# A change to a kernel

A Trainium2 kernel in raw Bass. Each change is traced through the code before it is run; then its result is given, and at the end why.

## The inputs

From the reference program:

~~~python
D_MODEL = 1024
BATCH = 1
SEQ = 512
DEPTH = 1
N_META = 16
EPS = 1e-6
D_FF = 2816
MLA_HEADS = 8
MLA_Q_RANK = 256
MLA_KV_RANK = 128
MLA_NOPE = 64
MLA_ROPE = 32
MLA_V = 64
ROPE_THETA = 10000.0
Q_BLOCK = 128
GDN_HEADS = 8
GDN_DK = 64
GDN_DV = 64
CONV_K = 4
CHUNK = 64
SPLITS = (MLA_Q_RANK, MLA_KV_RANK, MLA_ROPE,
          GDN_HEADS * GDN_DK, GDN_HEADS * GDN_DK, GDN_HEADS * GDN_DV,
          GDN_HEADS, GDN_HEADS, GDN_HEADS * GDN_DV,
          D_MODEL, D_MODEL)
D_IN = sum(SPLITS)
GDN_CONV_CH = 2 * GDN_HEADS * GDN_DK + GDN_HEADS * GDN_DV
HEAD_DIM = 64
D_MIX = D_MODEL
A_HEADS = D_MIX // 2 // HEAD_DIM
A_KV = A_HEADS // 4
B_HEADS = D_MIX // 2 // HEAD_DIM
B_KV = B_HEADS // 4
D_A = A_HEADS * HEAD_DIM
D_B = B_HEADS * HEAD_DIM
KV_A = A_KV * HEAD_DIM
KV_B = B_KV * HEAD_DIM
N_HEADS_TOTAL = A_HEADS + B_HEADS
SWA_WINDOW = 128
ATTN_BLOCK = 128
CMP_LEN = 32
CMP_STRIDE = 16
CMP_HIDDEN = 256
SEL_LEN = 64
SEL_TOPK = 16
NSA_WINDOW = 512
NSA_Q_CHUNK = 32
def setup_inputs(seed=0):
    out = dict(first_inputs(seed))
    for name, value in second_inputs(seed + 1).items():
        if name != "x":
            out[name + "_2"] = value
    return out
def setup_inputs(seed=0):
    import zlib
    import numpy as np
    out = dict(_drawn_inputs(seed))
    spreads = {}
    factors = {'ffn1_norm': 5.821,
     'mix_norm': 4.563,
     'q_norm': 8.0,
     'kv_norm': 8.0,
     'gdn_norm': 7.908,
     'ffn2_norm': 7.483,
     'final_norm': 2.902,
     'b_ada_2': 8.0,
     'norm_gain_2': 5.818,
     'b_nsa_gate_2': 8.0,
     'q_gain_a_2': 8.0,
     'k_gain_a_2': 8.0,
     'sinks_2': 49.783,
     'q_gain_b_2': 8.0,
     'k_gain_cmp_2': 8.0,
     'k_gain_sel_2': 8.0,
     'k_gain_win_2': 8.0,
     'cmp_pos_k_2': 8.0,
     'cmp_pos_v_2': 3.282,
     'w_cmp_k1_2': 5.766,
     'w_cmp_k2_2': 5.322,
     'rel_bias_2': 4.322}
    for name, (base, spread) in spreads.items():
        noise = np.random.default_rng([zlib.crc32(name.encode()), seed]).standard_normal(out[name].shape)
        drawn = base * np.exp(spread * noise) if base else spread * noise
        out[name] = __import__('jax').numpy.asarray(drawn.astype(out[name].dtype))
    for name, factor in factors.items():
        out[name] = (out[name] * factor).astype(out[name].dtype)
    return out
~~~

## The kernel

This version passes the check below. Parts that the changes do not touch are left out, as marked.

~~~python
import math
from contextlib import ExitStack
import numpy as np
import concourse.bass as bass
from concourse import mybir
P = 128
D_MODEL, SEQ, N_META, D_FF = 1024, 512, 16, 2816
EPS = 1e-6
KD = D_MODEL // P
T1 = N_META + SEQ
HT = T1 // 2
NH = 8
FJ = D_FF // P
FH = FJ // 2
QT = SEQ // P
CH = 64
NCH = (T1 + 48) // CH
PAD = NCH * CH - T1
NU = 4 * NCH
UB = 6
NB = NU // UB
SIDE = 3
LEVELS = 6
NCMP = 31
NEG = -1.0e30
SLOT = 2048
# ... lines 27 to 35 left out
for _name, _c, _ in STREAM:
# ... lines 37 to 49 left out
TABS = {}
# ... lines 51 to 55 left out
    TABS[_name] = _n
    _n += _c
NTAB = _n
GROUPS = 4 + 3 * QT
def build(nc, io):
# ... lines 61 to 63 left out
    def sem(name):
        return ctx.enter_context(nc.semaphore(name))
# ... lines 66 to 80 left out
    WHI_AT = top[0]
    WHI = place("WHI", [P, 2, SLOT], f32r)
    WLO_AT = top[0] + 4 * SLOT
    WLO = place("WLO", [P, 2, SLOT], f32r)
    TAB = place("TAB", [P, NTAB])
# ... lines 86 to 91 left out
    NSINK = place("NSINK", [P, NH])
# ... lines 93 to 96 left out
    def region(start, *items):
        off, out = start, []
        for name, shape, dtype in items:
            out.append(at(name, shape, dtype, off))
            off += size(shape)
            assert off <= 229344, (name, off)
        return out + [off]
# ... lines 104 to 107 left out
    RSTD, SQ, _ = region(a_u, ("RSTD", [P, T1], f32), ("SQ", [P, KD, T1], f32))
    _, _, GH, GL, TANH, SILU, GF, ADA, SILUC, JUNK, SILUT, _ = region(
# ... lines 110 to 113 left out
    GHS, GLS, _ = region(a_u + size([P, T1]) + size([P, 48]), ("GHS", [P, FH, SEQ], f32r), ("GLS", [P, FH, SEQ], f32r))
    REV = TAB[0:16, TABS["oh"]:TABS["oh"] + 383]
    NROW = NCH * CH
    PR, CT, CTT, CHI, CLO, CF, a_w1 = region(
        a_u, ("PR", [P, 4, T1], f32), ("CT", [P, 2, T1], f32), ("CTT", [P, 2, T1], f32),
        ("CHI", [P, 3, T1], f32r), ("CLO", [P, 3, T1], f32r), ("CF", [P, 3, T1], f32))
    RQ, RK, _ = region(a_u + 8 * size([P, T1]) + size([P, 3, T1]), ("RQ", [P, T1], f32), ("RK", [P, T1], f32))
    ROT, a_rot = region(a_u + 4 * size([P, T1]), ("ROT", [P, 4, SEQ], f32))
    KROT = PR
    QH, KH, a_qk = region(arena, ("QH", [96, NH, SEQ], f32), ("KH", [96, NH, T1], f32))
    assert a_qk <= a_u
    VM, PB1, PTS1, PTM, PM, ZERO, DSB1, OTF1, NM1, RS1, RI1, NMF1, a_at1 = region(
        a_qk, ("VM", [P, 5, SEQ], f32), ("PB1", [P, 2, 2, T1], f32), ("PTS1", [P, 2, 2, SEQ], f32),
        ("PTM", [P, P], f32), ("PM", [P, 2, NH, N_META], f32), ("ZERO", [P, P], f32r), ("DSB1", [P, SEQ], f32), ("OTF1", [P, SEQ], f32),
        ("NM1", [P, 4 * NH], f32), ("RS1", [P, 4 * NH], f32), ("RI1", [P, 4 * NH], f32),
        ("NMF1", [P, 4 * NH], f32))
    CHM, _ = region(a_qk, ("CHM", [P, 2, P], f32r))
    RW, GPA, a_rw = region(a_at1, ("RW", [P, 3, NROW], f32), ("GPA", [P, 5, NU], f32))
    a_ot = arena + 74752
    assert a_rw <= a_ot and a_w1 <= a_ot and a_rot <= a_at1
    OTH, OTL, a_tr = region(a_ot, ("OTH", [P, 4, SEQ], f32r), ("OTL", [P, 4, SEQ], f32r))
    GSQ, _ = region(a_tr - size([P, 8, T1]), ("GSQ", [P, 8, T1], f32))
    TR, a_prc = region(a_tr, ("TR", [40, 4, NROW], f32))
    EU, _ = region(a_tr, ("EU", U3, f32))
    PRC, GPB, _ = region(a_prc, ("PRC", [P, 12, NROW], f32), ("GPB", [P, NU], f32))
    CT1 = TAB[:, TABS["cos"]:TABS["cos"] + 2 * T1].rearrange("p (a b) -> p a b", a=2)
    GB, IT, VB, SV, SE, a_se = region(
        arena, ("GB", U3, f32), ("IT", U3, f32), ("VB", U3, f32), ("SV", [P, 2, 4, CH], f32),
        ("SE", [P, 4, CH], f32))
    assert a_se <= a_qk
    IX, QX, a_qx = region(WHI_AT + 4 * SLOT, ("IX", U3, f32), ("QX", U3, f32))
    assert a_qx <= WLO_AT + 4 * SEQ
    VTANH, _ = region(arena + 2 * size(U3), ("VTANH", [P, 4, T1], f32))
    KDEC, TTT, KBG, TB, UMB, AB, a_ab = region(
        a_qk, ("KDEC", U3, f32), ("TTT", U3, f32), ("KBG", U3, f32), ("TB", [P, SIDE, UB, CH], f32),
        ("UMB", [P, SIDE, UB, CH], f32), ("AB", [P, SIDE, UB, CH], f32))
    assert a_ab <= a_ot
    VN, _ = region(a_qk + 3 * size(U3), ("VN", [P, 2, 4, CH], f32))
    UL2, UH2, _ = region(a_prc + 12 * size([P, NROW]) - 2 * size([P, KD, SEQ]), ("UL2", [P, KD, SEQ], f32r),
                         ("UH2", [P, KD, SEQ], f32r))
    GOH, GOL, OSQ, OR, ZT, _ = region(
# ... lines 155 to 162 left out
    W1K, _ = region(a_v + 13 * size([P, SEQ]), ("W1K", [P, 16, 256], f32))
    W1V, _ = region(a_oc - size([P, QT, SEQ]) - size([P, 16, 256]), ("W1V", [P, 16, 256], f32))
    XP, _ = region(a_oc - size([P, QT, SEQ]), ("XP", [P, 2, 16, 64], f32))
    HTN, HCT, _ = region(a_oc, ("HTN", [P, 256], f32), ("HCT", [P, 256], f32))
    CPT, _ = region(a_oc, ("CPT", [NCMP, 2, NH, P], f32))
# ... lines 168 to 171 left out
    KSQ, KRS, _ = region(a_psq, ("KSQ", [P, 32], f32), ("KRS", [P, 32], f32))
    PSQ, PRS = (TAB[:, TABS[x]:TABS[x] + 2 * SEQ].rearrange("p (a b) -> p a b", a=2) for x in ("cos", "lvl"))
    CPB, _ = region(a_v, ("CPB", [P, 4 * NH, NCMP], f32))
    YH, YL, _ = region(arena, ("YH", [P, KD, SEQ], f32r), ("YL", [P, KD, SEQ], f32r))
    PB2, PTS2, NM2, RS2, RI2, NMF, _ = region(
        a_oc, ("PB2", [P, 2, 2, SEQ], f32), ("PTS2", [P, 2, 2, SEQ], f32), ("NM2", [P, 12 * NH], f32),
        ("RS2", [P, 12 * NH], f32), ("RI2", [P, 12 * NH], f32), ("NMF", [P, 2, 16], f32))
    OB, YF, _ = region(a_v, ("OB", [P, SEQ], f32), ("YF", [P, SEQ], f32))
    DSB = KEEP[:, 0:SEQ]
    PS = ctx.enter_context(nc.psum_tensor("PS", [P, 8, 512], f32))
# ... lines 182 to 190 left out
    def units(t, b):
        return t[:, b * UB:(b + 1) * UB, :]
    def over(ap, n):
        return ap.unsqueeze(1).to_broadcast([P, n, CH])
    def along(ap, n, w=CH):
        return ap.unsqueeze(2).to_broadcast([P, n, w])
# ... lines 197 to 234 left out
    pt_ps, pt_rdy, pv_done = sem("probs_t_in_psum"), sem("probs_t_ready"), sem("values_done")
    o_free, gn_rdy, gf_rdy = sem("o_psum_free"), sem("gate_normed"), sem("hidden_ready")
    ot_f, ot_hi, ot_lo, sink_e = sem("o_t_ready"), sem("o_t_hi"), sem("o_t_lo"), sem("sink_exp_ready")
    cv_m, cv_c, cv_t, cv_s = sem("conv_taps_added"), sem("conv_done"), sem("conv_tanh"), sem("conv_silu")
# ... lines 239 to 241 left out
    eu_a, it_a, vt_ps, vb_rdy = (sem(x) for x in (
        "k_exponentials_ready", "qk_exponentials_ready", "v_t_in_psum", "v_units_ready"))
    gp_ps, gp_ev, gp_x = sem("per_token_in_psum"), sem("per_token_read"), sem("per_token_exp")
    pr_ps, pr_rdy = sem("products_in_psum"), sem("products_ready")
    um_rdy, a_ps, ab_rdy, d_ps, t_rdy = (sem(x) for x in (
        "masked_ready", "a_in_psum", "a_ready", "update_in_psum", "inverse_updated"))
    uw_ps, u_rdy, w_rdy = sem("uw_in_psum"), sem("u_ready"), sem("w_ready")
# ... lines 249 to 260 left out
        "compress_tokens", "compress_tanh", "compress_transposed", "compress_hidden"))
    kc_ps, kc_f, kc_sq, kc_ss, kc_r, kc_rdy = (sem(x) for x in (
        "cmp_kv_psum", "cmp_kv_copied", "cmp_k_squared", "cmp_k_summed", "cmp_k_rstd", "cmp_k_ready"))
    cs_ps, cs_z, cs_e, cs_p, ct_ps, ct_ev, co_ps, co_rdy = (sem(x) for x in (
        "cmp_scores", "cmp_shifted", "cmp_exp", "cmp_probs", "cmp_probs_t", "cmp_probs_t_ready",
# ... lines 266 to 272 stand in the diff
    pc_rdy1, ri_rdy, den_ps, den_rdy, ob_rdy, far_rdy = (sem(x) for x in (
        "pair_probs_copied_1", "factors_ready", "factors_t_psum", "factors_t_ready", "branch_sum_ready",
        "far_min_ready"))
    U0, I0, G0 = 4 * NH, 4 * QT, QT
    class Chain:
# ... lines 278 to 290 left out
        after = chunk_width(ORDER[at_ + 1], 0) if at_ + 1 < len(ORDER) else 0
# ... lines 292 to 336 left out
    def head_pairs():
        out = []
        for qi in range(QT):
            for b, kind in enumerate(("A", "sel", "win")):
                for j in range(4):
                    first = max(qi - 1, 0) if kind == "A" else 0
                    w = P * (qi + 1 - first)
                    out.append(dict(qi=qi, b=b, kind=kind, j=j, first=first, w=w, near=min(w, 2 * P),
                                    group=3 * qi + b, last=j == 3))
        return out
    PAIRS = head_pairs()
    LATENT = [dict(g=g, qi=QT - 1 - g, j=j, w=P * (QT - g), n=N_META + P * (QT - g), last=j == 3)
# ... lines 349 to 359 left out
    def _(sp):
        sp.dma_start(COL[:, :], io["cols"]).then_inc(col_ld, 16)
# ... lines 362 to 365 left out
        sp.dma_start(TAB[:, 0:TABS["cos"]], io["tabs"][:, 0:TABS["cos"]]).then_inc(ones_ld, 16)
        def load(name):
            def body(n, j, turn, slot, nxt):
# ... lines 369 to 374 left out
                src = io[name][j] if name != "mg" else io["mg"][j, :, 0:w]
                sp.dma_start(RAW[:, slot, 0:w], src).then_inc(raw_ld[slot], 16)
                if isinstance(n, int) and n == 1:
                    sp.dma_start(RELB[:, :], io["rel"]).then_inc(tab_ld, 16)
                    sp.dma_start(TAB[:, TABS["cos"]:], io["tabs"][:, TABS["cos"]:]).then_inc(tab_ld, 16)
            return body
        def spread_rows():
            sp.wait_ge(gt_d, 6)
            sp.dma_start(io["rows"][0], RW[B8, 0, :]).then_inc(row_st, 16)
            sp.dma_start(io["rows"][1], RW[A8, 1, :]).then_inc(row_st, 16)
# ... lines 385 to 390 left out
                                 bass.AP(io["rows"].tensor, (NH * i + p) * NROW, [[0, CH], [2 * NROW, 4], [1, NROW]]))\
# ... lines 392 to 407 left out
    def _(pool):
# ... lines 409 to 416 left out
        G2, G1 = nc.gpsimd.tensor_tensor, nc.gpsimd.tensor_scalar
        pool.wait_ge(rot_rdy, 1)
        for h in (2, 6, 3, 7):
            rows = slice(32 * (h % 4), 32 * (h % 4) + 32)
            G2(QH[CH:96, h, :], ROT[rows, h // 4, :], ROT[rows, 2 + h // 4, :], ALU.add).then_inc(px_d, 1)
# ... lines 422 to 430 left out
        for b in range(NB):
            G2(units(EU, b), units(EU, b), decay(b), ALU.subtract).then_inc(px_d, 1)
        for b in range(NB):
            pool.wait_ge(px_d, 5 + b)
            G1(units(EU, b), units(EU, b), 16.0, None, ALU.min).then_inc(px_d, 1)
        pool.wait_ge(kn_ps, 9)
        for b in range(NB):
            G2(units(IX, b), units(QX, b), decay(b), ALU.subtract).then_inc(px_d, 1)
        for b in range(NB):
            pool.wait_ge(px_d, 17 + b)
            G1(units(IX, b), units(IX, b), 16.0, None, ALU.min).then_inc(px_d, 1)
        for b in range(NB):
            pool.wait_ge(px_d, 23 + b)
            G2(units(IX, b), units(IX, b), over(tab("mlater", 0, CH), UB), ALU.add).then_inc(px_d, 1)
        pool.wait_ge(cv_t, 12)
        for t in range(4):
            G2(VTANH[:, t, :], VTANH[:, t, :], PRC[:, 8 + t, PAD:], ALU.mult).then_inc(px_d, 1)
# ... lines 448 to 453 stand in the diff
        pool.dma_start(W2C[:, :, :, :], io["w2"]).then_inc(w1_ld, 16)
        pool.wait_ge(rev_st, 32)
        pool.wait_ge(hc_ps, 1)
        pool.dma_start(DT[:, :, :], bass.AP(io["rev"].tensor, 127, [[383, P], [P * 384, 16], [1, 256]]))\
# ... lines 458 to 461 left out
    def _(pe):
        mm = nc.tensor.matmul
        def mm3(out, slot, c, hi, lo, first, last, w=P):
            mm(out, WHI[:, slot, c:c + w], hi, start=first, stop=False)
# ... lines 466 to 612 left out
        def per_token(part):
            if part == 0:
                pe.wait_ge(gt_d, 6)
                pe.wait_ge(kv_rdy, 11)
                for m in range(5):
                    w = min(P, NROW - P * m)
                    mm(PS[0:w, 7, 24 * m:24 * m + 24].rearrange("c (i h) -> c i h", i=3), RW[:, 0, P * m:P * m + w],
                       IDENT[:, 32:P].rearrange("p (i c) -> p i c", i=3)[:, :, 0:NH], start=True, stop=True)
            else:
                for t in range(4):
                    last = mm(PS[:, 7, P + NCH * t:P + NCH * (t + 1)],
                              TAB[R8, TABS["sel"] + t * P:TABS["sel"] + (t + 1) * P],
                              RW[R8, 2, CH - 1:NROW:CH], start=True, stop=True)
                last.then_inc(gp_ps, 1)
# ... lines 627 to 657 stand in the diff
                if i < n:
                    x, s = LATENT[i], i % 2
                    if i == WIDE:
                        pe.wait_ge(exp_rdy, 2 * WIDE - 1)
                    elif i > WIDE:
# ... lines 663 to 684 left out
                if 0 <= i - 2 < n:
                    x, s = LATENT[i - 2], i % 2
                    for p in range(2):
# ... lines 688 to 696 left out
                        if p == 0 and x["last"]:
                            pe.wait_ge(gp_ev, 2)
                            if x["g"]:
                                pe.wait_ge(den_rdy, x["g"])
# ... lines 701 to 704 left out
                if 0 <= i - 3 < n:
# ... lines 706 to 708 left out
                    if x["j"] == 0 and x["g"]:
                        pe.wait_ge(o_free, x["g"])
# ... lines 711 to 723 left out
                    last.then_inc(pv_done, 1)
# ... lines 725 to 733 left out
        def pair_attention():
            n = len(PAIRS)
            for i in range(n + 3):
# ... lines 737 to 761 left out
                if 0 <= i - 2 < n and PAIRS[i - 2]["last"]:
                    g = PAIRS[i - 2]["group"]
                    pe.wait_ge(ri_rdy, G0 + g + 1)
                    if g:
                        pe.wait_ge(den_rdy, G0 + g)
# ... lines 767 to 771 left out
                if 0 <= i - 3 < n:
# ... lines 773 to 775 left out
                    if x["j"] == 0 and x["group"]:
                        pe.wait_ge(o_free, G0 + x["group"])
                    tiles_ = x["w"] // P
                    for t in range(tiles_):
                        for p in range(2):
                            rows = slice(CH * p, CH * (p + 1))
                            v = VT[:, x["first"] + t, P * x["b"] + CH * p:P * x["b"] + CH * (p + 1)]
                            last = mm(PS[rows, 6, P * x["j"]:P * (x["j"] + 1)], v,
                                      PTS2[:, s, p, t * P:(t + 1) * P], start=t == 0, stop=t == tiles_ - 1)
                    last.then_inc(pv_done, 1)
# ... lines 786 to 788 left out
        pe.wait_ge(px_d, 4)
        latent_attention()
        def un(t, u, p):
            return t[CH * p:CH * (p + 1), u, :]
        pe.wait_ge(pt_rdy, len(LATENT))
# ... lines 794 to 806 stand in the diff
                for x in range(SIDE):
                    i = SIDE * (LEVELS * g + lv) + x
                    pe.wait_ge(um_rdy, i + 1)
# ... lines 810 to 841 stand in the diff
                pe.wait_ge(t_rdy, SIDE * (LEVELS * (g + 1) - 1) + x + 1)
# ... lines 843 to 854 stand in the diff
        for n in range(NCH):
            pe.wait_ge(st_rdy, n + 1)
            def tiles(t, p, a):
                return slice(CH * p, CH * (p + 1)), t * NCH + n, slice(CH * a, CH * (a + 1))
            for t in range(4):
                for p in range(2):
                    rows, u, _ = tiles(t, p, 0)
                    last = mm(PS[rows, 0, t * CH:(t + 1) * CH], KBG[rows, u, :],
# ... lines 863 to 865 left out
            if n < NCH - 1:
                for t in range(4):
                    for p in range(2):
                        rows, u, _ = tiles(t, p, 0)
# ... lines 870 to 874 left out
            for t in range(4):
                for p in range(2):
                    rows, u, _ = tiles(t, p, 0)
# ... lines 878 to 1053 left out
    def _(act):
# ... lines 1055 to 1133 left out
        def conv_tanh(c):
            for t in (2 * c - 4, 2 * c - 3):
                act.wait_ge(cv_c, t + 1)
                if t >= 2:
                    act.wait_ge(cv_s, t - 1)
                A(CTT[:, t % 2, :], CT[:, t % 2, :], ACT.Tanh, scale=0.5).then_inc(cv_t, 1)
        def conv_squares(c):
            t = 2 * c - 4
            act.wait_ge(cv_s, t + 2)
# ... lines 1143 to 1192 left out
        for i, rows in enumerate((R8, A8)):
            A(RW[R8, i, PAD:].rearrange("p (b n) -> p b n", b=2), PS[rows, 4:6, 0:HT], ACT.Ln,
              bias=CST[rows, 4 + i:5 + i], scale=64.0 if i == 0 else 1.0).then_inc(l_r, 1)
        chain(A(CST[:, 3:4], EPS_AP, ACT.Exp))
        copy_query(2, 0)
# ... lines 1198 to 1204 stand in the diff
            last.then_inc(kd_rdy, 1)
        def latent_attention():
            n = len(LATENT)
            for i in range(n + 4):
                if 0 <= i - 1 < n:
                    x = LATENT[i - 1]
                    act.wait_ge(exp_rdy, 2 * i)
                    A(PM[:, x["g"] % 2, x["j"]:NH:4, :], PB1[:, (i - 1) % 2, :, 0:N_META], ACT.Copy)
                if 0 <= i - 2 < n:
                    w, s = LATENT[i - 2]["w"], i % 2
                    act.wait_ge(pt_ps, 2 * (i - 2) + 1)
                    if i >= 4:
                        act.wait_ge(pv_done, i - 3)
# ... lines 1218 to 1234 left out
                if 0 <= i - 2 < n and LATENT[i - 2]["last"]:
                    g = LATENT[i - 2]["g"]
                    act.wait_ge(den_ps, g + 1)
                    if g:
                        act.wait_ge(o_free, g)
                    A(DSB1[:, :], PS[:, 7, :], ACT.Copy).then_inc(den_rdy, 1)
# ... lines 1241 to 1246 left out
                if i == 6:
                    act.wait_ge(gt_d, 8)
                    A(GPB[:, :], GPA[:, 3, :], ACT.Exp).then_inc(gp_x, 1)
                    A(GPA[:, 1:3, :], GPA[:, 1:3, :], ACT.Exp).then_inc(gp_x, 1)
                    A(GPA[:, 4, :], GPA[:, 4, :], ACT.Exp).then_inc(gp_x, 1)
                if 7 <= i < 7 + NB:
                    b = i - 7
                    act.wait_ge(px_d, 11 + b)
                    A(units(EU, b), units(EU, b), ACT.Exp).then_inc(eu_a, 1)
                if 11 <= i < 11 + NB:
                    b = i - 11
                    act.wait_ge(px_d, 29 + b)
                    A(units(IX, b), units(IX, b), ACT.Exp).then_inc(it_a, 1)
                if 0 <= i - 4 < n and LATENT[i - 4]["last"]:
                    qi = LATENT[i - 4]["qi"]
                    act.wait_ge(ot_f, LATENT[i - 4]["g"] + 1)
                    A(OTH[:, 0:4, P * qi:P * (qi + 1)], OTF1[:, :].rearrange("p (f q) -> p f q", f=4),
                      ACT.Copy).then_inc(ot_hi, 1)
        def pair_attention():
            n = len(PAIRS)
            ys = 0
            for i in range(n + 5):
                if 0 <= i - 2 < n:
                    w = PAIRS[i - 2]["w"]
                    act.wait_ge(pt_ps, U0 + 2 * (i - 2) + 1)
                    if i >= 4:
                        act.wait_ge(pv_done, I0 + i - 3)
                    A(PTS2[:, i % 2, 0, 0:w], PS[:, 4, 0:w], ACT.Copy).then_inc(pt_rdy, 1)
                if 0 <= i - 2 < n and PAIRS[i - 2]["last"]:
                    g = PAIRS[i - 2]["group"]
                    act.wait_ge(den_ps, G0 + g + 1)
                    if g:
                        act.wait_ge(o_free, G0 + g)
                    A(DSB, PS[:, 7, :], ACT.Copy).then_inc(den_rdy, 1)
# ... lines 1281 to 1305 left out
        for g in range(NB // SIDE):
            for lv in range(1, LEVELS):
                for x in range(SIDE):
                    act.wait_ge(a_ps, SIDE * (LEVELS * g + lv) + x + 1)
                    if lv > 1 or g:
                        act.wait_ge(d_ps, SIDE * ((LEVELS - 1) * g + lv - 2) + x + 1)
# ... lines 1312 to 1314 left out
                if k < KD:
                    if k == 0:
                        act.wait_ge(vt_ps, NB)
# ... lines 1318 to 1457 left out
    def _(dve):
        V = nc.vector
        chain = Chain(dve, dve_chain)
        TT, STT, TS = V.tensor_tensor, V.scalar_tensor_tensor, V.tensor_scalar
# ... lines 1462 to 1557 left out
        for i in range(2):
# ... lines 1559 to 1561 left out
            TT(first_half(WLO, i), first_half(RAW, i), first_half(WHI, i).bitcast(f32), ALU.subtract).then_inc(lo_rdy, 1)
# ... lines 1563 to 1601 left out
        def conv_tap(t, d, y):
            x, w, e = PRC[:, t, PAD:], col("conv", 4 * t + d), 3 - d
            if d == 3:
                if t >= 2:
                    dve.wait_ge(cv_s, t - 1)
# ... lines 1607 to 1626 left out
        def conv_silu(c):
            for t in (2 * c - 4, 2 * c - 3):
                dve.wait_ge(cv_t, t + 1)
                dve.wait_ge(cv_c, t + 1)
                STT(PRC[:, t, PAD:], CTT[:, t % 2, :], 1.0, CT[:, t % 2, :], ALU.add, ALU.mult)\
                    .then_inc(cv_s, 1)
# ... lines 1633 to 1650 left out
        def gate_sums():
            V.tensor_tensor_scan(RW[R8, 2, :], TR[R8, 3, :], TR[R8, 2, :], 0.0, ALU.mult, ALU.add)\
                .then_inc(gt_d, 1)
            V.tensor_copy(RW[A8, 0, :], TR[R8, 1, :]).then_inc(dve_chain, 1)
            chain.n += 1
        def gate_exponents():
            dve.wait_ge(gt_d, 5)
            dve.wait_ge(l_r, 2)
            STT(RW[A8, 1, :], RW[R8, 0, :], -0.5, RW[R8, 2, :], ALU.mult, ALU.add).then_inc(dve_chain, 1)
            TT(TR[R8, 2, :], RW[R8, 2, :], TR[R8, 1, :], ALU.subtract).then_inc(dve_chain, 1)
            chain.n += 2
            dve.wait_ge(dve_chain, chain.n)
            chain(STT(RW[B8, 0, :], RW[R8, 1, :], -0.5, TR[R8, 2, :], ALU.mult, ALU.add))
            STT(RW[R8, 0, :], RW[R8, 1, :], 0.5, RW[R8, 2, :], ALU.mult, ALU.add).then_inc(gt_d, 1)
        def gate_columns():
            dve.wait_ge(gp_ps, 1)
# ... lines 1667 to 1674 stand in the diff
            TS(GPA[:, 1, :], GPA[:, 1, :], -1.0, -math.log(2.0), ALU.mult, ALU.add).then_inc(gt_d, 1)
            TT(GPA[:, 4, :], GPA[:, 3, :], GPA[:, 0, :], ALU.subtract).then_inc(gt_d, 1)
        def with_conv(n, j, turn, slot, nxt):
            into(n, j, turn, slot, nxt)
            chain.n += 1
# ... lines 1680 to 1683 left out
            if j == 7:
                dve.wait_ge(c_lo, 1)
                V.memset(RW[:, 0:2, :], 0.0).then_inc(gt_d, 1)
# ... lines 1687 to 1695 left out
            if j == 5:
                dve.wait_ge(c_hi, 1)
                TT(CLO[:, :, :], CF[:, :, :], CHI[:, :, :].bitcast(f32), ALU.subtract).then_inc(c_lo, 1)
# ... lines 1699 to 1719 left out
        dve.wait_ge(cv_s, 8)
# ... lines 1721 to 1744 left out
        def value_tile(t):
# ... lines 1746 to 1748 left out
            else:
                dve.wait_ge(kn_ps, 9)
                TT(VM[:, 0, :].rearrange("r (j p d) -> r p j d", j=4, p=2),
                   PS[:, 4, 0:SEQ].rearrange("r (p j d) -> r p j d", p=2, j=4),
                   tab("hm", 0, NH).rearrange("r (p j) -> r p j", p=2).unsqueeze(3).to_broadcast([P, 2, 4, CH]),
                   ALU.mult).then_inc(kv_rdy, 1)
        def delta_products(b):
            if b == 0:
                dve.wait_ge(gp_x, 3)
                dve.wait_ge(eu_a, NB)
                dve.wait_ge(it_a, NB)
# ... lines 1760 to 1781 stand in the diff
                if i < n:
                    x, s = LATENT[i], i % 2
                    w = x["n"]
                    def minima(p):
                        c = 2 * i + p
# ... lines 1787 to 1820 left out
                if 0 <= i - 2 < n:
                    w = LATENT[i - 2]["w"]
                    dve.wait_ge(pt_ps, 2 * (i - 2) + 2)
                    if i >= 4:
                        dve.wait_ge(pv_done, i - 3)
                    V.tensor_copy(PTS1[:, i % 2, 1, 0:w], PS[:, 5, 0:w]).then_inc(pc_rdy1, 1)
                value_taps(i)
                if 0 <= i - 5 < n and LATENT[i - 5]["last"]:
                    qi = LATENT[i - 5]["qi"]
                    sl = slice(P * qi, P * (qi + 1))
# ... lines 1831 to 1838 stand in the diff
                    dve.wait_ge(den_rdy, g + 1)
                    TT(OTF1[:, :], PS[:, 6, :], DSB1[:, :], ALU.mult).then_inc(o_free, 1)
                    dve.wait_ge(o_free, g + 1)
                    dve.sem_inc(ot_f, 1)
        def pair_attention():
# ... lines 1844 to 1847 left out
            for i in range(n + 6):
                if i < n:
# ... lines 1850 to 1857 left out
                    for p in range(2):
# ... lines 1859 to 1861 left out
                        first = NSINK[:, h:h + 1] if x["kind"] == "A" else NMF[:, p, fars - 1:fars] if w > near else 3.0e38
# ... lines 1863 to 1889 left out
                if 0 <= i - 2 < n:
                    w = PAIRS[i - 2]["w"]
                    dve.wait_ge(pt_ps, U0 + 2 * (i - 2) + 2)
                    if i >= 4:
                        dve.wait_ge(pv_done, I0 + i - 3)
                    V.tensor_copy(PTS2[:, i % 2, 1, 0:w], PS[:, 5, 0:w]).then_inc(pc_rdy1, 1)
                if 0 <= i - 5 < n and PAIRS[i - 5]["last"] and PAIRS[i - 5]["kind"] != "sel":
# ... lines 1897 to 1900 left out
                    TT(YL[:, f:f + 4, sl], tiles4(YF[:, :]), YH[:, f:f + 4, sl].bitcast(f32), ALU.subtract)\
                        .then_inc(ot_lo, 1)
                if 0 <= i - 3 < n and PAIRS[i - 3]["last"]:
                    x = PAIRS[i - 3]
                    g, qi = x["group"], x["qi"]
                    dve.wait_ge(pv_done, I0 + i - 2)
                    dve.wait_ge(den_rdy, G0 + g + 1)
                    if x["kind"] == "win":
                        TT(YF[:, :], PS[:, 6, :], DSB, ALU.mult).then_inc(o_free, 1)
                        dve.wait_ge(o_free, G0 + g + 1)
                        TT(OB[:, :], OB[:, :], YF[:, :], ALU.add).then_inc(ob_rdy, 1)
                    else:
                        TT(OB[:, :], PS[:, 6, :], DSB, ALU.mult).then_inc(o_free, 1)
                        dve.wait_ge(o_free, G0 + g + 1)
# ... lines 1915 to 1917 left out
                    else:
                        if x["kind"] == "win":
                            dve.wait_ge(ob_rdy, 2 * qi + 2)
                        ys += 1
                        f0 = 13 if x["kind"] == "A" else 17
# ... lines 1923 to 1961 stand in the diff
                    dve.wait_ge(gq_rdy, 1)
                    TT(pair_rows(GB)[:, lv - 1, :], PRC[:, lv - 1, :], pair_rows(GB)[:, lv - 1, :], ALU.mult)
                for x in range(SIDE):
                    b = SIDE * g + x
                    dve.wait_ge(d_ps, SIDE * ((LEVELS - 1) * g + lv - 1) + x + 1)
                    dve.wait_ge(t_rdy, SIDE * (LEVELS * g + lv - 1) + x + 1)
                    def bank(k):
                        return PS[:, 2 * x + k, 0:UB * CH].rearrange("p (r c) -> p r c", c=CH)
# ... lines 1970 to 1977 stand in the diff
                V.tensor_copy(units(VB, b), PS[:, 2 * x, 0:UB * CH].rearrange("p (r c) -> p r c", c=CH))\
                    .then_inc(u_rdy, 1)
        chain(V.memset(SV[:, 0, :, :], 0.0))
        dve.sem_inc(st_rdy, 1)
        for n in range(NCH):
            ws = PS[:, 0, 0:4 * CH].rearrange("p (t c) -> p t c", c=CH)
            sa = PS[:, 1, 0:4 * CH].rearrange("p (t c) -> p t c", c=CH)
            if n < NCH - 1:
                egl = GPB[:, :].rearrange("p (t n) -> p t n", n=NCH)[:, :, n:n + 1].to_broadcast([P, 4, CH])
# ... lines 1987 to 1990 left out
            TT(VN[:, n % 2, :, :], chunk_of(VB, n), ws, ALU.subtract).then_inc(vn_rdy, 1)
# ... lines 1992 to 2000 left out
        dve.wait_ge(o_ev, NCH)
# ... lines 2002 to 2012 left out
        def delta_low(c):
            sl = slice(2 * c, 2 * c + 2)
            dve.wait_ge(goh_rdy, c + 1)
            TT(GOL[:, sl, :], OR[:, sl, :], GOH[:, sl, :].bitcast(f32), ALU.subtract).then_inc(gol_rdy, 1)
# ... lines 2017 to 2061 left out
        def shifted_low(k):
            dve.wait_ge(uh_rdy, KD * ROUND[5] + k + 1)
            STT(ULS[:, k, :], SQ[:, k, tokens], MOD[:, k:k + 1], UHS[:, k, :].bitcast(f32), ALU.add,
                ALU.subtract).then_inc(ul_rdy, 1)
# ... lines 2066 to 2344 left out
def program(nc, shapes):
    io = {n: nc.dram_tensor("in_" + n, s, mybir.dt.float32, kind="ExternalInput").ap()
          for n, s in shapes.items()}
    io["rev"] = nc.dram_tensor("rev", [16, P, 384], mybir.dt.float32).ap()
    io["rows"] = nc.dram_tensor("rows", [2, NH, NCH * CH], mybir.dt.float32).ap()
    io["rev0"] = nc.dram_tensor("rev0", [16], mybir.dt.float32).ap()
    io["out"] = nc.dram_tensor("out", [KD, P, SEQ], mybir.dt.float32, kind="ExternalOutput").ap()
# ... lines 2352 to 2361 left out
~~~

## The check

Each version is built for the chip and then run in the instruction-level simulator with its race detector on. The run must end, and the outputs must be finite and agree with the reference within bounds. A version can fail by a data race, a semaphore race, a deadlock, NaN or inf, wrong values, a read of memory that it has not written, or a refusal by the build. The simulator fills memory that was never written with NaN and refuses most reads of bytes that still belong to an earlier tile.

## Change 1, to the kernel above

~~~diff
--- before.py
+++ after.py
@@ -266,7 +266,7 @@
         "cmp_o_psum", "cmp_o_ready"))
     out_st, cs_n = sem("out_stored"), sem("cmp_probs_scaled")
     sink_s, se_rdy = sem("sink_shifted"), sem("state_decayed")
-    kd_rdy = sem("decayed_keys_ready")
+    kd_rdy, kb_rdy = sem("decayed_keys_ready"), sem("scaled_keys_ready")
     kv_rdy, row_st, kx_ld, qx_ld, px_d = (sem(x) for x in (
         "key_or_value_copied", "gate_rows_stored", "k_rows_spread",
         "q_rows_spread", "exponents_shifted"))
@@ -448,6 +448,15 @@
         for t in range(4):
             pool.wait_ge(px_d, 35 + t)
             G2(PRC[:, 8 + t, PAD:], PRC[:, 8 + t, PAD:], VTANH[:, t, :], ALU.add).then_inc(cv_s, 1)
+        LVL = TAB[:, TABS["lvl"]:TABS["lvl"] + LEVELS * CH].rearrange("p (l c) -> p l c", c=CH)
+        for i in range(NB * LEVELS):
+            g, lv, x = i // (SIDE * LEVELS), i // SIDE % LEVELS, i % SIDE
+            if lv == 0:
+                pool.wait_ge(pr_rdy, SIDE * g + x + 1)
+            if i >= SIDE:
+                pool.wait_ge(a_ps, i - SIDE + 1)
+            G2(UMB[:, x, :, :], units(EU, SIDE * g + x), LVL[:, lv:lv + 1, :].to_broadcast([P, UB, CH]), ALU.mult)\
+                .then_inc(um_rdy, 1)
         pool.wait_ge(ss_done, TURN[5])
         pool.dma_start(W1V[:, :, :], io["w1v"]).then_inc(w1_ld, 16)
         pool.dma_start(W1K[:, :, :], io["w1k"]).then_inc(w1_ld, 16)
@@ -627,31 +636,51 @@
         def cvu(group, u, p):
             t, n = divmod(u, NCH)
             return PRC[CH * p:CH * (p + 1), 4 * group + t, n * CH:(n + 1) * CH]
+        def turned(group, u, bank, r):
+            for p in range(2):
+                last = mm(PS[CH - CH * p:P - CH * p, bank, r * CH:(r + 1) * CH], cvu(group, u, p),
+                          TAB[CH * p:CH * (p + 1), TABS["i64"]:TABS["i64"] + CH], start=True, stop=True)
+            return last
+        def turned_keys(b, r):
+            if r == 0 and b == 0:
+                pe.wait_ge(den_rdy, QT)
+            elif r == 0 and b == 1:
+                pe.wait_ge(o_free, QT)
+            elif r == 0:
+                pe.wait_ge(kb_rdy, (1, 2, 4, 5)[b - 2])
+            turned(1, b * UB + r, 7 if b in (0, 2) else 6, r)
+        def turned_values(b, r):
+            if r == 0 and b == 0:
+                pe.wait_ge(cv_s, 12)
+                pe.wait_ge(kb_rdy, 3)
+            elif r == 0 and b == 3:
+                pe.wait_ge(kb_rdy, 6)
+            elif r == 0:
+                pe.wait_ge(vb_rdy, (1, 2, 0, 3, 4)[b - 1])
+            last = turned(2, b * UB + r, 6 if b in (3, 5) else 7, r)
+            if r == UB - 1:
+                last.then_inc(vt_ps, 1)
+        def across(b, k):
+            if b == 1 and k < UB:
+                turned_keys(0, k)
+            elif b == 2:
+                turned_keys(1 + k // UB, k % UB)
+            elif b >= 3 and k < UB:
+                turned_keys(b, k)
+            elif b >= 3:
+                turned_values(b - 3, k - UB)
         def qk_products(b):
             for r in range(UB):
                 u = b * UB + r
-                for p in range(2):
-                    rows = slice(CH * p, CH * (p + 1))
-                    def bank(i):
-                        return PS[rows, 3 * (b % 2) + i, r * CH:(r + 1) * CH]
-                    i64 = TAB[rows, TABS["i64"]:TABS["i64"] + CH]
-                    mm(bank(0), cvu(1, u, p), cvu(1, u, p), start=True, stop=True)
-                    mm(bank(1), cvu(1, u, p), cvu(0, u, p), start=True, stop=True)
-                    last = mm(bank(2), cvu(1, u, p), i64, start=True, stop=True)
+                for k in range(max(3 * (r - 2), 0), 3 * max(r - 1, 0)):
+                    across(b, k)
+                for i in range(3):
+                    for p in range(2):
+                        rows = slice(CH * p, CH * (p + 1))
+                        last = mm(PS[rows, 3 * (b % 2) + i, r * CH:(r + 1) * CH], cvu(1, u, p),
+                                  (cvu(1, u, p), cvu(0, u, p), TAB[rows, TABS["i64"]:TABS["i64"] + CH])[i],
+                                  start=True, stop=True)
             last.then_inc(pr_ps, 1)
-        def v_transposes(b):
-            if b == 0:
-                pe.wait_ge(cv_s, 12)
-                pe.wait_ge(o_free, QT)
-            if b >= 2:
-                pe.wait_ge(vb_rdy, b - 1)
-            for r in range(UB):
-                u = b * UB + r
-                for p in range(2):
-                    rows = slice(CH * p, CH * (p + 1))
-                    last = mm(PS[rows, 6 + b % 2, r * CH:(r + 1) * CH], cvu(2, u, p),
-                              TAB[rows, TABS["i64"]:TABS["i64"] + CH], start=True, stop=True)
-            last.then_inc(vt_ps, 1)
         def latent_attention():
             n = len(LATENT)
             for i in range(n + 3):
@@ -794,13 +823,10 @@
         pe.wait_ge(pc_rdy1, len(LATENT))
         for b in range(1, NB):
             if b >= 2:
-                pe.wait_ge(pr_rdy, 2 * (b - 1))
+                pe.wait_ge(pr_rdy, b - 1)
                 pe.wait_ge(kd_rdy, b - 1)
             qk_products(b)
-            if b >= NB - 3:
-                for v in range(2):
-                    v_transposes(2 * (b - NB + 3) + v)
-        pe.wait_ge(pr_rdy, 2 * (NB - 1))
+        pe.wait_ge(pr_rdy, NB - 1)
         pe.wait_ge(kd_rdy, NB - 1)
         for g in range(NB // SIDE):
             for lv in range(LEVELS):
@@ -810,32 +836,43 @@
                     if lv == 0:
                         if g:
                             pe.wait_ge(u_rdy, SIDE * (g - 1) + x + 1)
-                        elif x == 2:
-                            pe.wait_ge(pr_rdy, 2 * NB)
+                            pe.wait_ge(w_rdy, SIDE * (g - 1) + x + 1)
+                        elif x == 1:
+                            pe.wait_ge(pr_rdy, NB)
                             pe.wait_ge(kd_rdy, NB)
                     else:
                         pe.wait_ge(t_rdy, i - SIDE + 1)
                     for r in range(UB):
+                        cols = slice(r * CH, (r + 1) * CH)
+                        if lv == 0:
+                            for p in range(2):
+                                rows = slice(CH * p, CH * (p + 1))
+                                mm(PS[rows, 2 * x, cols], UMB[rows, x, r, :],
+                                   TAB[rows, TABS["i64"]:TABS["i64"] + CH], start=True, stop=True)
                         for p in range(2):
                             rows = slice(CH * p, CH * (p + 1))
-                            last = mm(PS[rows, 2 * x, r * CH:(r + 1) * CH], UMB[rows, x, r, :],
-                                      TAB[rows, TABS["i64"]:TABS["i64"] + CH] if lv == 0 else
-                                      TB[rows, x, r, :], start=True, stop=True)
+                            last = mm(PS[CH - CH * p:P - CH * p, 2 * x + 1 if lv == 0 else 2 * x, cols],
+                                      TAB[rows, TABS["i64"]:TABS["i64"] + CH] if lv == 0 else UMB[rows, x, r, :],
+                                      UMB[rows, x, r, :] if lv == 0 else TB[rows, x, r, :], start=True, stop=True)
                     last.then_inc(a_ps, 1)
+                if g == 0 and lv < 2:
+                    for b in ((3, 4), (5,))[lv]:
+                        for r in range(UB):
+                            turned_values(b, r)
                 for x in range(SIDE if lv else 0):
                     b = SIDE * g + x
                     pe.wait_ge(ab_rdy, SIDE * ((LEVELS - 1) * g + lv - 1) + x + 1)
-                    if lv == 1 and g:
-                        pe.wait_ge(w_rdy, b - SIDE + 1)
                     for r in range(UB):
                         u = b * UB + r
+                        cols = slice(r * CH, (r + 1) * CH)
+                        if lv < LEVELS - 1:
+                            for p in range(2):
+                                mm(PS[CH * p:CH * (p + 1), 2 * x, cols], un(TTT, u, 1 - p),
+                                   AB[CH - CH * p:P - CH * p, x, r, :], start=True, stop=True)
                         for p in range(2):
-                            rows = slice(CH * p, CH * (p + 1))
-                            if lv < LEVELS - 1:
-                                mm(PS[rows, 2 * x, r * CH:(r + 1) * CH], un(TTT, u, p),
-                                   AB[rows, x, r, :], start=True, stop=True)
-                            last = mm(PS[rows, 2 * x + 1, r * CH:(r + 1) * CH], AB[rows, x, r, :],
-                                      un(TTT, u, p), start=True, stop=True)
+                            other = slice(CH - CH * p, P - CH * p)
+                            last = mm(PS[other, 2 * x + 1, cols], AB[other, x, r, :], un(TTT, u, 1 - p),
+                                      start=True, stop=True)
                     last.then_inc(d_ps, 1)
             for x in range(SIDE):
                 b = SIDE * g + x
@@ -843,12 +880,13 @@
                 pe.wait_ge(vb_rdy, b + 1)
                 for r in range(UB):
                     u = b * UB + r
+                    cols = slice(r * CH, (r + 1) * CH)
                     for p in range(2):
-                        rows = slice(CH * p, CH * (p + 1))
-                        mm(PS[rows, 2 * x, r * CH:(r + 1) * CH], un(TTT, u, p), un(VB, u, p),
+                        mm(PS[CH * p:CH * (p + 1), 2 * x, cols], un(TTT, u, 1 - p), un(VB, u, 1 - p),
                            start=True, stop=True)
-                        last = mm(PS[rows, 2 * x + 1, r * CH:(r + 1) * CH], un(KBG, u, p),
-                                  un(TTT, u, p), start=True, stop=True)
+                    for p in range(2):
+                        last = mm(PS[CH * p:CH * (p + 1), 2 * x + 1, cols], un(KBG, u, 1 - p), un(TTT, u, 1 - p),
+                                  start=True, stop=True)
                 last.then_inc(uw_ps, 1)
         pe.wait_ge(u_rdy, NB)
         pe.wait_ge(w_rdy, NB)
@@ -1198,7 +1236,9 @@
         copy_query(3, 1)
         copy_key(4, 2, 2)
         def decayed_keys(b):
-            act.wait_ge(pr_rdy, 2 * b + 1 if b else 2)
+            if b == 0:
+                act.wait_ge(pv_done, len(LATENT))
+            act.wait_ge(pr_ps, b + 1)
             for r in range(UB):
                 u = b * UB + r
                 last = A(KDEC[:, u, :], PS[:, 3 * (b % 2) + 2, r * CH:(r + 1) * CH], ACT.Copy, scale=GPA[:, 4, u:u + 1])
@@ -1667,8 +1707,10 @@
             for e in range(2):
                 for p in range(2):
                     src = PS[CH * e:CH * (e + 1), 7, 0:15 * NH].rearrange("c (m i t p) -> c i m t p", i=3, m=5, p=2)
-                    last = V.tensor_copy(GPA[CH * p:CH * (p + 1), 0:3, :].rearrange("c i (t n) -> c i n t", t=4)[
-                        :, :, e:NCH:2, :], src[:, :, 0:5 - e, :, p])
+                    for first, q in ((0, p), (1, 1 - p)):
+                        i = slice(first, 1 + 2 * first)
+                        last = V.tensor_copy(GPA[CH * q:CH * (q + 1), i, :].rearrange("c i (t n) -> c i n t", t=4)[
+                            :, :, e:NCH:2, :], src[:, i, 0:5 - e, :, p])
             last.then_inc(gp_ev, 1)
             V.tensor_copy(GPA[:, 3, :], PS[:, 7, P:P + NU]).then_inc(gp_ev, 1)
             dve.wait_ge(gp_ev, 2)
@@ -1760,22 +1802,19 @@
             dve.wait_ge(pr_ps, b + 1)
             def bank(i):
                 return PS[:, 3 * (b % 2) + i, 0:UB * CH].rearrange("p (r c) -> p r c", c=CH)
-            def keys():
-                TT(units(KBG, b), bank(2), along(GPA[:, 2, b * UB:(b + 1) * UB], UB), ALU.mult).then_inc(pr_rdy, 1)
-            def products():
-                TT(units(EU, b), bank(0), units(EU, b), ALU.mult)
-                TT(units(IT, b), bank(1), units(IX, b), ALU.mult).then_inc(pr_rdy, 1)
-            if b:
-                keys()
-                products()
-            else:
-                products()
+            TT(units(EU, b), bank(0), units(EU, b), ALU.mult)
+            TT(units(IT, b), bank(1), units(IX, b), ALU.mult).then_inc(pr_rdy, 1)
+        def turned_bank(i):
+            return PS[:, i, 0:UB * CH].rearrange("p (r c) -> p r c", c=CH)
+        def scaled_keys(b):
+            if b == 0:
                 dve.wait_ge(pv_done, len(LATENT))
-                keys()
+            dve.wait_ge(pr_ps, max(b + 1, min(b + 2, 3)))
+            TT(units(KBG, b), turned_bank(7 if b in (0, 2) else 6), along(GPA[:, 2, b * UB:(b + 1) * UB], UB),
+               ALU.mult).then_inc(kb_rdy, 1)
         def values_by_beta(b):
             dve.wait_ge(vt_ps, b + 1)
-            TT(units(VB, b), PS[:, 6 + b % 2, 0:UB * CH].rearrange("p (r c) -> p r c", c=CH),
-               along(GPA[:, 1, b * UB:(b + 1) * UB], UB), ALU.mult).then_inc(vb_rdy, 1)
+            TT(units(VB, b), turned_bank(6 if b in (3, 5) else 7), along(GPA[:, 1, b * UB:(b + 1) * UB], UB), ALU.mult).then_inc(vb_rdy, 1)
         def latent_attention():
             n = len(LATENT)
             for i in range(n + 6):
@@ -1831,8 +1870,11 @@
                     dve.wait_ge(ot_hi, LATENT[i - 5]["g"] + 1)
                     TT(OTL[:, 0:4, sl], OTF1[:, :].rearrange("p (f q) -> p f q", f=4),
                        OTH[:, 0:4, sl].bitcast(f32), ALU.subtract).then_inc(ot_lo, 1)
-                if i >= n + 2 and i < n + 4:
-                    delta_products(i - n - 2)
+                if i == n + 2:
+                    delta_products(0)
+                if i == n + 3:
+                    scaled_keys(0)
+                    delta_products(1)
                 if 0 <= i - 3 < n and LATENT[i - 3]["last"]:
                     g = LATENT[i - 3]["g"]
                     dve.wait_ge(pv_done, i - 2)
@@ -1923,39 +1965,28 @@
                         STT(tiles4(YF[:, :]), tiles4(OB[:, :]), 0.5, P2[:, f0:f0 + 4, P * qi:P * (qi + 1)], ALU.mult,
                             ALU.mult).then_inc(ot_f, 1)
         latent_attention()
+        scaled_keys(1)
+        scaled_keys(2)
         delta_products(2)
-        delta_products(3)
-        LVL = TAB[:, TABS["lvl"]:TABS["lvl"] + LEVELS * CH].rearrange("p (l c) -> p l c", c=CH)
+        for b in range(3, NB):
+            scaled_keys(b)
+            values_by_beta(b - 3)
+            delta_products(b)
         identity = over(tab("i64", 0, CH), UB)
         for g in range(NB // SIDE):
-            def mask_level(lv, x):
-                if lv:
-                    dve.wait_ge(a_ps, SIDE * (LEVELS * g + lv - 1) + x + 1)
-                TT(UMB[:, x, :, :], units(EU, SIDE * g + x),
-                   LVL[:, lv:lv + 1, :].to_broadcast([P, UB, CH]), ALU.mult).then_inc(um_rdy, 1)
-            if g == 0:
-                values_by_beta(0)
-                values_by_beta(1)
-                delta_products(NB - 2)
-            for x in range(SIDE):
-                mask_level(0, x)
-            if g == 0:
-                values_by_beta(2)
-                values_by_beta(3)
-                delta_products(NB - 1)
-                values_by_beta(4)
-                values_by_beta(5)
             for x in range(SIDE):
                 i = SIDE * LEVELS * g + x
-                dve.wait_ge(um_rdy, i + 1)
-                V.tensor_tensor(units(TTT, SIDE * g + x), identity, UMB[:, x, :, :], ALU.subtract)
                 dve.wait_ge(a_ps, i + 1)
                 TT(TB[:, x, :, :], identity, PS[:, 2 * x, 0:UB * CH].rearrange("p (r c) -> p r c", c=CH),
-                   ALU.subtract).then_inc(t_rdy, 1)
-                dve.wait_ge(t_rdy, i + 1)
-                mask_level(1, x)
+                   ALU.subtract)
+                TT(units(TTT, SIDE * g + x), identity,
+                   PS[:, 2 * x + 1, 0:UB * CH].rearrange("p (r c) -> p r c", c=CH), ALU.subtract).then_inc(t_rdy, 1)
+            if g == 0:
+                values_by_beta(3)
+                values_by_beta(4)
             for lv in range(1, LEVELS):
                 if g == 0 and lv == 2:
+                    values_by_beta(5)
                     n = START["z"]
                     lo_part(n, n % 2, WIDTH["z"])
                 if g == 0 and lv < LEVELS - 1:
@@ -1970,8 +2001,6 @@
                     if lv < LEVELS - 1:
                         TT(TB[:, x, :, :], TB[:, x, :, :], bank(0), ALU.subtract)
                     TT(units(TTT, b), units(TTT, b), bank(1), ALU.subtract).then_inc(t_rdy, 1)
-                    if lv < LEVELS - 1:
-                        mask_level(lv + 1, x)
             for x in range(SIDE):
                 b = SIDE * g + x
                 dve.wait_ge(uw_ps, b + 1)
~~~

### Trace

1. Hunks in diff order.
 - Semaphore `kb_rdy` is added.
 - Pool gains the 36 writes of `UMB` (`um_rdy`), waiting on `pr_rdy` and `a_ps`.
 - PE: `turned_keys` and `turned_values` write banks 6 and 7 half-swapped; `qk_products` calls `across`; `v_transposes` goes.
 - PE main: `pr_rdy` counts halve; level 0 also writes bank `2x+1`; `turned_values(3..5)` move into levels 0 and 1; the `TTT`, `VB`, `KBG` operands swap halves.
 - ACT: `decayed_keys` waits on `pv_done` and `pr_ps`.
 - DVE: the `GPA` copy is swapped for rows 1 and 2; `scaled_keys` is split out; `values_by_beta` changes banks and place; mask writes and the `UMB`-based `TTT` go; `values_by_beta(5)` moves to `lv == 2`.

2. Constants: T1 = 528, NCH = 9, NU = 36, NB = 6, 16 entries in `LATENT`, QT = 4. In `qk_products`, r = 0, 1 give no k; r = 2..5 give k 0..2, 3..5, 6..8, 9..11. So qk1 carries K0, qk2 K1 and K2, qk3 K3 and V0, qk4 K4 and V1, qk5 K5 and V2. V3 and V4 follow level 0, V5 follows level 1. qk0 carries none.

3. Are banks 6 and 7 reused only after they are read? Bank 7 order: K0, K2, V0, V1, V2, V4. Waits: K0 `den_rdy` 4, K2 `kb_rdy` 1, V0 `kb_rdy` 3, V1 `vb_rdy` 1, V2 `vb_rdy` 2, V4 `vb_rdy` 3. Bank 6 order: K1, K3, K4, K5, V3, V5. Waits: `o_free` 4, `kb_rdy` 2, 4, 5, 6, then `vb_rdy` 4. Each names the previous reader. The tuple's 0 belongs to b = 3, which takes its own branch. Closed.

4. Does `scaled_keys` wait for its own transposes? `max(b + 1, min(b + 2, 3))` gives 2, 3, 3, 4, 5, 6, the counts after qk1, qk2, qk2, qk3, qk4, qk5. These match step 2, and the Trainium skill's TensorE page says matmuls complete in program order. Closed.

5. Is there a cycle? qk2 waits `pr_rdy` 1 and `kd_rdy` 1, both from qk0's output. K1 needs `o_free` 4 (DVE trip 18), K2 needs `kb_rdy` 1 (trip 19, after `pr_ps` 2). qk3 needs `pr_rdy` 2, from `delta_products(1)` in trip 19, and K3 needs `kb_rdy` 2, before `delta_products(2)`. V3 needs `kb_rdy` 6, which precedes `delta_products(5)`; level 0 for x = 1 already waits `pr_rdy` 6. V4 needs `vb_rdy` 3, from `values_by_beta(2)`, before it. V5 needs `vb_rdy` 4, issued after the DVE's level 0. No cycle shows.

6. Half swap. `turned` moves half p to half 1-p. `GPA` row 0 keeps half p; rows 1 and 2 use `q = 1 - p`, so the scales of `KBG` and `VB` follow their data. Level 0 puts the transposed product in place on bank 2x and the copy through `i64` on the other half of bank 2x+1, so `TTT` sits swapped. Final products take `un(TTT, u, 1 - p)`, `un(VB, u, 1 - p)` and `un(KBG, u, 1 - p)` and output half p. Level 1 and up: `UMB[rows]` with `TB[rows]` lands on the other half, so `AB` is swapped; the updates read `AB[other]` with `TTT` of half 1-p, on matching partitions. Closed.

7. New timing of overlaid buffers needs byte offsets from `a_qk`. `VM` 0-10240, `PB1` to 18688, `PTS1` to 26880, `PTM` to 27392, `PM` to 28416, `ZERO` to 28928, `DSB1` to 30976, `OTF1` to 33024, four 128-byte items to 33536 = `a_at1`. `RW` 6912 bytes to 40448, `GPA` 5·36·4 = 720 to 41168. Second overlay: `KDEC`, `TTT`, `KBG` to 27648, `TB` to 32256, `UMB` to 36864, `AB` to 41472. Cross-check: `a_qk` = arena + 16384 + 16896 = arena + 33280, and 33280 + 41472 = 74752, exactly the `a_ot` offset in `assert a_ab <= a_ot`.
 So `AB[:, 2]` is 39936-41472 and contains all of `GPA`.

8. Do all reads of `GPA` precede the first `AB[:, 2]` write? `values_by_beta` reads `GPA[:, 1, ...]`, bytes 40592-40736. ACT's loop starts at `lv = 1` and waits `a_ps` 6 for x = 2. Before the change, `values_by_beta(0..5)` stood ahead of every `t_rdy` increment on the DVE, and level 1 on PE waits `t_rdy`.
 Now the DVE runs: `TB` and `TTT` for x = 0, 1, 2 with `t_rdy` 1, 2, 3, then `values_by_beta(3)` and `(4)`.
 PE: level 0, V3, V4, then level 1 with `um_rdy` 4..6 and `t_rdy` 1..3, raising `a_ps` to 6. Neither `vb_rdy` 4 nor 5 is waited for on that path: V4 waits `vb_rdy` 3, and V5 with `vb_rdy` 4 is issued after all of level 1's `a_ps`. `um_rdy` 6 comes from Pool after `a_ps` 3. Thus ACT's write of `AB[:, 2]` and the DVE's reads of `GPA[:, 1]` for b = 3 and 4 have no ordering edge. The printed ACT waits are `a_ps` and, for `lv > 1 or g`, `d_ps`; at lv = 1, g = 0 only `a_ps`. The writing line itself is left out, but `ab_rdy` feeds PE's read of all of `AB[..., x, r, :]`. This is a data race.

9. `values_by_beta(5)` at `lv == 2`: by then the DVE has waited `d_ps` 3, which PE raised after `ab_rdy` 3. So `AB[:, 2]` is already written when `GPA[:, 1, 30:36]` (bytes 40712-40736, inside `AB` r = 3) is read. Those betas are replaced by `AB` values.

10. Pool's `UMB[:, 0]` is 32256-33792 and covers the tail of `OTF1` (30976-33024). Its printed wait is `pr_rdy` 1, raised by `delta_products(0)` in DVE trip 18, ahead of the same trip's `TT(OTF1[:, :], PS[:, 6, :], DSB1...)` for g = 3 and of the trip-20 read for `OTL`. Formerly the DVE wrote `UMB` itself after the latent loop. Pool also waited `cv_t` 12 earlier, and the lines that place those tanh calls are left out, so an accidental order cannot be excluded; nothing printed gives one. A second likely race.

11. `decayed_keys(0)` with `pv_done` 16: `KDEC` overlays `VM`, whose last readers are the PV matmuls. `KBG` overlays `PTS1`, guarded by the same wait in `scaled_keys(0)`. Closed. Pool's operands `EU`, `LVL` and `UMB` are all SBUF, legal for GpSimd.

12. Weighing: the banks, counts and halves are coherent, but moving mask and value work off its old place breaks the overlay of `GPA` under `AB`, and probably of `OTF1` under `UMB`. The unordered pairs of steps 8 and 10 come before the clobbered read of step 9, and a race detector sees them whatever the timing. The forecast is a data race.

Verdict before the run: it fails with a data race (chance of passing: 5 in 100).

### Result

The version failed with a data race.

~~~text
RaceCondition: Single-core race (core 0)
WRITE(UMB_127) without proper synchronization with prior op READ(OTF1_100) which is DVE instruction #491, but this WRITE is only synchronized with DVE instructions through #486.
Prior Instruction I-12383 : DVE TensorTensor wait:S[o_t_hi]>=4 out=[dt.float32r@OTL_109_set:[[2048, 128], [512, 4], [1, 128]]] in=[dt.float32@OTF1_100_set:[[512, 128], [1, 512]], dt.float32@OTH_108_set:[[2048, 128], [512, 4], [1, 128]]] op=AluOpType.subtract  update:S[o_t_lo]++1
Current Instruction I-665 :  PL TensorTensor wait:S[products_ready]>=1 out=[dt.float32@UMB_127_set:[[1152, 128], [1, 384]]] in=[dt.float32@EU_112_set:[[2304, 128], [1, 384]], dt.float32@TAB_53_set+2424:[[3703, 128], [0, 6], [1, 64]]] op=AluOpType.mult  update:S[masked_ready]++1
~~~

## Trying a fix

Step 10: Pool's I-665 writes `UMB` after `products_ready` 1, ordered with DVE only through #486; I-12383, #491, still reads `OTF1`. Pool needs `ot_lo` 4. Steps 8 and 9 name the same slip for `GPA` under `AB[:, 2]`; ACT needs `vb_rdy` 6, with `values_by_beta(5)` ahead of level 1.

~~~diff
--- before.py
+++ after.py
@@ -450,4 +450,5 @@
             G2(PRC[:, 8 + t, PAD:], PRC[:, 8 + t, PAD:], VTANH[:, t, :], ALU.add).then_inc(cv_s, 1)
         LVL = TAB[:, TABS["lvl"]:TABS["lvl"] + LEVELS * CH].rearrange("p (l c) -> p l c", c=CH)
+        pool.wait_ge(ot_lo, QT)
         for i in range(NB * LEVELS):
             g, lv, x = i // (SIDE * LEVELS), i // SIDE % LEVELS, i % SIDE
@@ -1348,4 +1349,6 @@
                 for x in range(SIDE):
                     act.wait_ge(a_ps, SIDE * (LEVELS * g + lv) + x + 1)
+                    if g == 0 and lv == 1 and x == SIDE - 1:
+                        act.wait_ge(vb_rdy, NB)
                     if lv > 1 or g:
                         act.wait_ge(d_ps, SIDE * ((LEVELS - 1) * g + lv - 2) + x + 1)
@@ -1985,7 +1988,7 @@
                 values_by_beta(3)
                 values_by_beta(4)
+                values_by_beta(5)
             for lv in range(1, LEVELS):
                 if g == 0 and lv == 2:
-                    values_by_beta(5)
                     n = START["z"]
                     lo_part(n, n % 2, WIDTH["z"])
~~~

`ot_lo` 4 follows the last `OTF1` reads on ACT and DVE. `vb_rdy` 6 follows every `GPA[:, 1]` read. The new waits should not deadlock: V5 needs level 1's products and `vb_rdy` 4, while those products need no `AB`. The remaining risk is another overlay in left-out lines, such as `UL2` over `EU`, now that Pool reads `EU`. Passing is more likely than not. Chance of passing: 72 in 100.

The patched version passed the check.

The pass confirms that the patches together leave no fault that the check reports; it was not run on a chip. The `ot_lo` wait cures the reported race and adds no more order than needed. The `GPA` mend was not tested alone, and it rests on ACT's left-out `AB` write. It gives up the place of `values_by_beta(5)` at `lv == 2`, and ACT's third level 1 `AB` write now waits for it. The forecast placed `UL2` over `EU` in left-out lines, but that overlay is printed: `UL2` starts at `a_prc` - 5120, which is 4096 bytes into the 9216 bytes of `EU`. The lines that write `UL2`, and so their waits, are left out.

## Why change 1 failed

The rule is that a write to bytes of an overlay needs a wait that covers the last read of them by another engine; the message states it, and the overlap comes from the code. Before the change the DVE itself wrote `UMB`, after `latent_attention()`. The Trainium skill's overview calls unsynchronized access by parallel engines a real hazard, so on a chip `OTL` or the mask product could be corrupted (not run).

The trace in hindsight. The reported pair is step 10's, which the trace ranked as a second, likely race; step 8 carried its verdict. The result settles step 10's doubt: the `cv_t` waits give no accidental order. Steps 8 and 9, `GPA` (40448-41168) under `AB[:, 2]` (39936-41472), were not reached by the failing run; the patched version orders the reads of `GPA[:, 1]` before that write, so its pass does not test them alone. Step 8 rests on ACT's left-out `AB` write, step 11 on left-out reads of `VM`.

To carry over. When work moves from one engine to another, list every overlay of its output buffer and check that the new engine is ordered, by its own wait or through a chain of waits, after each earlier access of those bytes. When a read moves later, check the same for the next write of its bytes.
